# A change to a kernel

A Trainium2 kernel in raw Bass. Each change is traced through the code before it is run; then its result is given, and at the end why.

## The inputs

From the reference program:

~~~python
D_MODEL = 1024
BATCH = 1
SEQ = 256
DEPTH = 2
N_MIXERS = 2
D_FF = 2816
HG_HEADS = 8
HG_KEY = D_MODEL // HG_HEADS
HG_VAL = D_MODEL // HG_HEADS
HG_CHUNK = 64
FOX_HEADS = 16
FOX_HEAD_DIM = D_MODEL // FOX_HEADS
Q_BLOCK = 128
N_HG_LAYERS = (DEPTH + 1) // 2
N_FOX_LAYERS = DEPTH // 2
EPS = 1e-6
MASK_VALUE = -1e30
MIN_GATE = 1e-30
N_A_LAYERS = DEPTH // 2
N_B_LAYERS = DEPTH - N_A_LAYERS
CONV_WIDTH = 3
N_HEADS = 16
N_KV_GROUPS = 4
HEADS_PER_GROUP = N_HEADS // N_KV_GROUPS
HEAD_DIM = D_MODEL // N_HEADS
N_BRANCH = 3
CMP_BLOCK = 32
CMP_STRIDE = 16
CMP_HIDDEN = 2 * HEAD_DIM
SLC_BLOCK = 64
N_SELECT = 16
WINDOW = 512
N_BUCKETS = 32
MAX_EXACT = N_BUCKETS // 2
MAX_DISTANCE = 4096
NEG = -1e30
BIG = 1e30
_drawn_inputs = setup_inputs
def setup_inputs(seed=0):
    out = dict(first_inputs(seed))
    for name, value in second_inputs(seed + 1).items():
        if name != "x":
            out[name + "_2"] = value
    return out
def setup_inputs(seed=0):
    import zlib
    import numpy as np
    out = dict(_drawn_inputs(seed))
    spreads = {}
    factors = {'fox_q_norm_g': 5.418,
     'fox_k_norm_g': 6.003,
     'ffn1_norm_2': 5.656,
     'ffn2_norm_2': 8.0,
     'attn_q_norm_2': 8.0,
     'kv_norm_2': 8.0,
     'k_norm_2': 8.0,
     'cmp_pe_k_2': 8.0,
     'cmp_pe_v_2': 27.456,
     'rel_bias_2': 4.354}
    for name, (base, spread) in spreads.items():
        noise = np.random.default_rng([zlib.crc32(name.encode()), seed]).standard_normal(out[name].shape)
        drawn = base * np.exp(spread * noise) if base else spread * noise
        out[name] = __import__('jax').numpy.asarray(drawn.astype(out[name].dtype))
    for name, factor in factors.items():
        out[name] = (out[name] * factor).astype(out[name].dtype)
    return out
~~~

## The kernel

This version passes the check below. Parts that the changes do not touch are left out, as marked.

~~~python
from contextlib import ExitStack
import numpy as np
import concourse.bass as bass
import concourse.mybir as mybir
from concourse.alu_op_type import AluOpType as ALU
ACT = mybir.ActivationFunctionType
AX = mybir.AxisListType
F32 = mybir.dt.float32
F32R = mybir.dt.float32r
I32 = mybir.dt.int32
P = 128
D = 1024
KT = D // P
T = 256
NT = T // P
# ... lines 16 to 18 left out
CW = 512
# ... lines 20 to 24 left out
DH = 64
GROUPS = 4
CMP_BLOCK, CMP_STRIDE = 32, 16
# ... lines 28 to 34 left out
G_NORM = 0
G_FFN1, G_MIX, G_FFN2 = 48, 64, 80
G_KV = 96
G_CONV = 104
G_LB = 128
G_FOXQ, G_FOXK, G_NSAQ, G_KN = 136, 137, 138, 139
# ... lines 41 to 44 left out
S_HGRN, S_FOX, S_CONV, S_KV, S_NSA = 1, 4, 7, 9, 11
S_FFN = [0, 2, 3, 5, 6, 8, 10, 12]
FFN_GAIN = [G_NORM, G_NORM + 16, G_NORM + 24, G_NORM + 40, G_FFN1, G_FFN2, G_FFN1 + 8, G_FFN2 + 8]
N0 = [sum(CHUNKS[k] for k in STAGES[:s]) for s in range(len(STAGES))]
N_ALL = sum(CHUNKS[k] for k in STAGES)
U = [0, 1, 3, 4, 5, 7, 8, 9, 11, 12, 13, 14, 16]
# ... lines 51 to 66 stand in the diff
hg_zero hg_sig hg_k hg_silu hg_f hg_mm hg_kq hg_pt hg_pa hg_v hg_silu_g hg_gg hg_pv hg_sq hg_rec hg_root hg_out
fx_set fx_gain fx_z fx_ln fx_lf fx_nct fx_nct_turned fx_cc fx_v fx_g fx_sig fx_sc fx_s fx_m fx_exp fx_turned fx_pt fx_pv
fx_scaled fx_gated
# ... lines 70 to 80 left out
    def wait_ge(self, sem, value):
        if value > self.met.get(sem.name, 0):
            self.e.wait_ge(sem, value)
            self.met[sem.name] = value
# ... lines 85 to 95 left out
        self.xt_hi_ = sb("xt_hi_", [P, KT, T], F32R)
        self.xt_lo_ = sb("xt_lo_", [P, KT, T], F32R)
        self.xg = sb("xt_full", [P, 2, CW])
# ... lines 99 to 108 left out
        self.ident = sb("ident", [P, P])
        self.gains = sb("gains", [P, G_ROWS])
        self.rstd_ = sb("rstd_", [P, NT])
        self.diag_ = sb("diag_", [P, NT, P])
# ... lines 113 to 121 left out
        self.bank = [self.ps(f"bank{t}") for t in range(2)]
        self.accs = [self.ps(f"acc{i}") for i in range(4)]
        self.tr = [self.ps(f"tr{i}") for i in range(2)]
# ... lines 125 to 142 left out
    def piece(self, tile, n, half, k=None):
# ... lines 144 to 175 left out
        self.cv_yy = self.area(2048, KT, T)
# ... lines 177 to 252 left out
def sp_program(g, sp):
    def chunk(n):
# ... lines 255 to 257 left out
        for half in range(2):
            sp.wait_ge(g.w_lo, 8 * (n - 1) + 4 * half + 4)
# ... lines 260 to 285 left out
    for t in range(NT):
        for half in range(2):
            cols = slice(half * CW, (half + 1) * CW)
            sp.wait_ge(g.x_new, 4 * X[-1] + 2 * t + half + 1)
# ... lines 290 to 301 stand in the diff
    for f in range(2 if feature_major else 1):
        c = slice((2 * t + f) * P, (2 * t + f + 1) * P)
# ... lines 304 to 311 stand in the diff
                mm(o, wh[:, par, k, c], g.xt_hi_[:, k, :], start=first, stop=False)
                mm(o, wh[:, par, k, c], g.xt_lo_[:, k, :], start=False, stop=False)
                last = mm(o, wl[:, par, k, c], g.xt_hi_[:, k, :], start=False, stop=end)
            else:
                o = out[:, 0:w]
                mm(o, g.xt_hi_[:, k, tok], wh[:, par, k, 0:w], start=first, stop=False)
                mm(o, g.xt_hi_[:, k, tok], wl[:, par, k, 0:w], start=False, stop=False)
                last = mm(o, g.xt_lo_[:, k, tok], wh[:, par, k, 0:w], start=False, stop=end)
    last.then_inc(g.prod, 1)
def act_split(g, act, n, half, k=None):
# ... lines 322 to 324 left out
    act.wait_ge(g.prod, 2 * (n - 2) + 2)
    w = g.source[n][1]
    raw = g.raw[:, half, :, 0:w] if k is None else g.raw[:, half, k, 0:w]
    act.e.activation(g.piece(g.wh, n, half, k), raw, ACT.Copy).then_inc(g.w_hi, 4 if k is None else 1)
def dve_split(g, dve, n, half, k=None):
# ... lines 330 to 334 left out
    dve.e.tensor_tensor(g.piece(g.wl, n, half, k), raw, g.piece(g.wh, n, half, k).bitcast(F32),
                        ALU.subtract).then_inc(g.w_lo, 4 if k is None else 1)
# ... lines 337 to 348 left out
def x_tile(g, t, k):
    return g.x[:, t, k * P:(k + 1) * P]
def pe_wait_x(g, pe, s, t, half):
    before = s - 2 if s > 0 and STAGES[s - 1] == "kv" else s - 1
    if s == 0:
        pe.wait_ge((g.x_in0, g.x_in1)[t], 16)
    elif STAGES[before] == "ffn":
        pe.wait_ge(g.x_new, 4 * X[before] + 2 * t + half + 1)
    else:
        pe.wait_ge(g.x_new, 4 * X[before] + 2 * half + t + 1)
def act_wait_x(g, act, s, t, half):
    before = s - 2 if s > 0 and STAGES[s - 1] == "kv" else s - 1
    if s == 0:
        act.wait_ge((g.x_in0, g.x_in1)[t], 16)
    elif STAGES[before] == "ffn":
# ... lines 364 to 386 stand in the diff
        act_wait_x(g, act, s, t, half)
        act.wait_ge(g.squares, 4 * s + 2 * t + half)
        act.e.activation(g.sq[:], g.x[:, t, half * CW:(half + 1) * CW], ACT.Square,
                         accum_out=g.sums[:, t, half:half + 1]).then_inc(g.squares, 1)
def act_root(g, act, s, t):
    act.wait_ge(g.ms, 2 * s + t + 1)
# ... lines 393 to 460 stand in the diff
            ins.then_inc(g.turned, 1)
def act_turn_o(g, act, u, n):
    for t in range(NT):
        for half in range(2):
# ... lines 465 to 478 stand in the diff
            if c:
                pe.wait_ge(g.x_new, 4 * X[s] + t + 1)
            pe_product(g, pe, n + c, t, g.bank[t], u, both=both)
# ... lines 482 to 484 left out
def dve_out(g, dve, s, n):
    for c in range(2):
        def read(t):
            cols = slice(c * CW, (c + 1) * CW)
            dve.wait_ge(g.prod, 2 * (n + c) + t + 1)
            dve.e.tensor_tensor(g.x[:, t, cols], g.bank[t][:], g.x[:, t, cols], ALU.add).then_inc(g.x_new, 1)
        elementwise_chunk(g, dve, dve_split, n + c, read)
def pe_ffn(g, pe, f, slot=None, chunks=1):
# ... lines 493 to 497 left out
    def turn(c):
        if c == 0 and f == 0:
            pe.wait_ge(g.other_gains, 1)
        for t in range(NT):
            pe.wait_ge(g.h, 22 * f + 2 * c + t + 1)
        pe.wait_ge(g.ht_lo, 12 * f + c)
        for i in range(FC // P):
            for t in range(NT):
                at = i * NT + t
                ins = pe.e.transpose(g.tr[0][:, at * P:(at + 1) * P], g.h_[:, t, i * P:(i + 1) * P], g.ident[:])
        ins.then_inc(g.h_turned, 1)
# ... lines 509 to 566 left out
def act_ffn(g, act, f, slot=None, first=None, loads=None, chunks=1):
# ... lines 568 to 578 left out
    def turn(c):
        act.wait_ge(g.h_turned, 12 * f + c + 1)
        used_out(c)
        act.e.activation(g.hth[:], g.tr[0][:].rearrange("p (i n) -> p i n", n=P), ACT.Copy).then_inc(g.ht_hi, 1)
    for c in range(NCH):
        def read(t):
            act.wait_ge(g.prod, 2 * (n0 + c) + t + 1)
            act.wait_ge(g.rstd, 2 * s + t + 1)
            act.wait_ge(g.h, 22 * f + 2 * (c - 1) + t + 1)
            act.e.activation(g.silu_[:, t, :], g.bank[t][:, 0:FC], ACT.Silu,
                             scale=g.rstd_[:, t:t + 1]).then_inc(g.silu, 1)
        if c:
            act.wait_ge(g.landed_out, 16 * (m_of(f, c - 1) + 1))
            used_out(c - 1)
# ... lines 593 to 599 stand in the diff
        act.wait_ge(g.landed_out, 16 * (m_of(f, c) + 1))
        act.e.activation(g.oh[:, i], g.raw_out[:, i], ACT.Copy).then_inc(g.wo_hi, 1)
        act.wait_ge(g.h_turned, 12 * f + c + i + 1)
        act.e.activation(g.hth[:, i * NT:(i + 1) * NT], g.tr[i][:, 0:T].rearrange("p (i n) -> p i n", n=P),
                         ACT.Copy).then_inc(g.ht_hi, 1)
# ... lines 605 to 611 stand in the diff
                            ALU.subtract).then_inc(g.ht_lo, 1)
    for c in range(NCH):
        def read(t):
            dve.wait_ge(g.silu, 22 * f + 2 * c + t + 1)
            dve.wait_ge(g.h_turned, 12 * f + c)
            dve.wait_ge(g.rstd, 2 * s + t + 1)
            dve.e.scalar_tensor_tensor(g.h_[:, t, :], g.bank[t][:, FC:2 * FC], g.rstd_[:, t:t + 1], g.silu_[:, t, :],
                                       ALU.mult, ALU.mult).then_inc(g.h, 1)
        if c:
            dve.wait_ge(g.wo_hi, 2 * m_of(f, c - 1) + 2)
# ... lines 622 to 628 stand in the diff
        dve.e.tensor_tensor(g.ol[:, i], g.raw_out[:, i], g.oh[:, i].bitcast(F32), ALU.subtract).then_inc(g.wo_lo, 1)
        dve.wait_ge(g.ht_hi, 12 * f + c + i + 1)
        pair = slice(i * NT, (i + 1) * NT)
        dve.e.tensor_tensor(g.htl[:, pair], g.tr[i][:, 0:T].rearrange("p (i n) -> p i n", n=P),
                            g.hth[:, pair].bitcast(F32), ALU.subtract).then_inc(g.ht_lo, 1)
    for t in range(NT):
        for half in range(2):
            cols, a = slice(half * CW, (half + 1) * CW), 2 * t + half
            dve.wait_ge(g.acc, 4 * f + a + 1)
            dve.e.scalar_tensor_tensor(g.x[:, t, cols], g.accs[a][:], 0.5, g.x[:, t, cols], ALU.mult,
                                       ALU.add).then_inc(g.x_new, 1)
def pool_conv(g, pool):
    for i in range(4):
        pool.wait_ge(g.x_new, 4 * X[S_CONV - 1] + i + 1)
    pool.e.memset(g.cv_uu[:, :, 0:2], 0.0).then_inc(g.cv_zero, 1)
def pe_conv(g, pe):
# ... lines 645 to 658 left out
    pe_out(g, pe, S_CONV, U_CONV_Z, n0 + 6, both=True)
def act_conv(g, act):
    n0 = N0[S_CONV]
    act_turn_x(g, act, S_CONV)
    for c in range(6):
        def read(t):
            if c < 2:
                n = 2 * c + t
                act.wait_ge(g.prod, 2 * (n0 + c) + t + 1)
                act.e.activation(g.cv_uu[:, 2 * n:2 * n + 2, 2:], g.bank[t][:].rearrange("p (f n) -> p f n", f=2),
                                 ACT.Copy).then_inc(g.cv_c, 1)
        elementwise_chunk(g, act, act_split, n0 + c, read)
# ... lines 671 to 681 stand in the diff
            n = 2 * (c % 2) + t
            pair, banked = slice(2 * n, 2 * n + 2), g.bank[t][:].rearrange("p (f n) -> p f n", f=2)
            if c in (2, 3):
                dve.wait_ge(g.prod, 2 * (n0 + c) + t + 1)
                dve.wait_ge(g.cv_c, n + 1)
                dve.wait_ge(g.cv_zero, 1)
                dve.e.tensor_tensor(u[:, pair, 2:], banked, u[:, pair, 2:], ALU.mult).then_inc(g.cv_u, 1)
                dve.wait_ge(g.cv_u, n + 1)
                for k in range(2 * n, 2 * n + 2):
                    tap = [g.gains[:, G_CONV + j * KT + k:G_CONV + j * KT + k + 1] for j in range(3)]
                    at = dve.step(dve.e.tensor_scalar(y[:, k], u[:, k, 0:T], tap[0], None, ALU.mult))
                    dve.wait_ge(g.own_dve, at)
                    at = dve.step(dve.e.scalar_tensor_tensor(y[:, k], u[:, k, 1:T + 1], tap[1], y[:, k], ALU.mult, ALU.add))
                    dve.wait_ge(g.own_dve, at)
                    dve.e.scalar_tensor_tensor(y[:, k], u[:, k, 2:T + 2], tap[2], y[:, k], ALU.mult,
                                               ALU.add).then_inc(g.cv_y, 1)
            elif c in (4, 5):
                dve.wait_ge(g.prod, 2 * (n0 + c) + t + 1)
                dve.wait_ge(g.cv_y, 2 * n + 2)
# ... lines 701 to 709 stand in the diff
        pool.wait_ge(g.x_new, 4 * X[S_HGRN - 1] + i + 1)
    pool.e.memset(g.hg_scores[:], 0.0).then_inc(g.hg_zero, 1)
# ... lines 712 to 784 left out
def act_hgrn(g, act):
# ... lines 786 to 788 left out
    def step(i):
# ... lines 790 to 793 left out
        for tile in range(NT if level == 7 else 1):
# ... lines 795 to 798 left out
            if level == 7:
                act.e.activation(pt[0:m, grp, tile].rearrange("p (h n) -> p h n", h=4)[:, :, m:],
                                 acc[0:m, 0:4 * m].rearrange("p (h n) -> p h n", h=4), ACT.Copy).then_inc(g.hg_pa, 1)
            else:
                act.e.activation(pt[:, grp, 2], acc[:], ACT.Copy).then_inc(g.hg_pa, 1)
    def values(grp, t):
# ... lines 805 to 807 left out
        act.e.activation(g.sq[:], g.accs[a][:], ACT.Square).then_inc(g.hg_sq, 1)
# ... lines 809 to 813 left out
    for c in range(8):
        def read(t):
            i = c % 2
            n = 2 * i + t
            act.wait_ge(g.prod, 2 * (n0 + c) + t + 1)
            src = g.bank[t][:].rearrange("p (f n) -> p f n", f=2)
            if c < 2:
                act.e.activation(g.prods[1][:, 2 * n:2 * n + 2], src, ACT.Sigmoid).then_inc(g.hg_sig, 1)
                act.e.activation(g.hg_kk[:, 2 * n:2 * n + 2], src, ACT.Sigmoid, scale=-1.0).then_inc(g.hg_sig, 1)
            elif c < 4:
                act.e.activation(g.hg_qq[:, 2 * n:2 * n + 2], src, ACT.Silu).then_inc(g.hg_silu, 1)
            elif c < 6:
                act.e.activation(g.hg_vv[:, t, i * CW:(i + 1) * CW], g.bank[t][:], ACT.Copy).then_inc(g.hg_v, 1)
# ... lines 827 to 831 left out
    act_turn_o(g, act, U_HGRN_O, n0 + 8)
    act_out(g, act, n0 + 8)
# ... lines 834 to 840 stand in the diff
        hs = slice(4 * grp, 4 * grp + 4)
        m = 2 ** (level - 1) if level else 0
        if level < 8:
            dve.wait_ge(g.hg_mm, hg_mm_at(i, 1))
        if level == 0:
            dve.wait_ge(g.hg_f, 4)
            dve.e.tensor_tensor(qq[:, hs], qq[:, hs], prods[1][:, hs], ALU.mult).then_inc(g.hg_kq, 1)
        elif level < 8:
# ... lines 849 to 862 left out
            dve.e.tensor_tensor(half(qq[:, hs], 1), half(qq[:, hs], 1), other(0), ALU.mult).then_inc(g.hg_kq, 1)
        if level <= 6:
            for tile in range(NT):
# ... lines 866 to 869 left out
                dve.e.copy_predicated(
                    pt[:, grp, tile].rearrange("p (h n) -> p h n", h=4), mask,
                    g.accs[2 * ((i + 1) % 2) + tile][:].rearrange("p (h n) -> p h n", h=4)).then_inc(g.hg_pt, 1)
    sums = g.small[:, 0, 0:2].rearrange("p a n -> p (a n)")[:, 0:16]
    ms, r = g.small[:, 0, 2], g.small[:, 0, 3]
# ... lines 875 to 928 left out
        ins = pe.e.transpose(g.tr[t][:, i * P:(i + 1) * P], src(i), g.ident[:])
    ins.then_inc(g.hr_turned, 1)
def act_turn_heads(g, act, j, dst, gain):
    act.wait_ge(g.hr_turned, j + 1)
    act.e.activation(dst, g.tr[j % 2][:].rearrange("p (i n) -> p i n", i=4), ACT.Copy,
                     scale=g.gains[:, gain:gain + 1]).then_inc(g.hr_done, 1)
# ... lines 935 to 943 left out
def dve_head_squares(g, dve, j, heads):
    t = j % 2
    ss, ms = (g.small[:, t, i, 0:heads] for i in range(2))
# ... lines 947 to 954 left out
        ins = dve.e.tensor_tensor(o, src.rearrange("p (h d) -> p h d", h=heads),
                                  g.small[:, j % 2, 2, 0:heads].unsqueeze(2).to_broadcast([P, heads, DH]), ALU.mult)
# ... lines 957 to 986 left out
def pe_fox(g, pe):
    n0, u = N0[S_FOX], U[S_FOX]
    pe_turn_x(g, pe, S_FOX)
    turn = lambda j: pe_turn_heads(g, pe, J_FOX + j, lambda i: g.fx_tmp[
# ... lines 991 to 1006 left out
        ins = mm(o, lo[:, k], g.xt_hi_[:, k, :], start=False, stop=(k == KT - 1))
# ... lines 1008 to 1072 left out
def act_fox(g, act):
# ... lines 1074 to 1077 left out
    def turn(j):
        c = j // 2
        dst, gain = (g.fx_qt, G_FOXQ) if c < 2 else (g.fx_kt, G_FOXK)
        act_turn_heads(g, act, J_FOX + j, dst[:, 4 * (c % 2):4 * (c % 2) + 4, (j % 2) * P:(j % 2 + 1) * P], gain)
# ... lines 1082 to 1092 left out
    act.wait_ge(g.own_act, act.step(act.e.activation(e, e, ACT.Exp, scale=-1.0)))
# ... lines 1094 to 1101 left out
    def turn_p(i):
# ... lines 1103 to 1106 left out
        act.e.activation(g.fx_ptb[:, i % 2, 0:n], g.tr[0][:, 0:n], ACT.Copy).then_inc(g.fx_pt, 1)
    slot = fx_slots(scores, turn_p, lambda i: None, lambda: None)
    for c in range(4, 8):
        def read(t):
            i = c % 2
            act.wait_ge(g.prod, 2 * (n0 + c) + t + 1)
            if c < 6:
                act.e.activation(g.fx_vv[:, t, i * CW:(i + 1) * CW], g.bank[0][:], ACT.Copy).then_inc(g.fx_v, 1)
                return
            cols = g.fx_gate[:, t, i * CW:(i + 1) * CW]
            if i == 0:
                act.e.activation(cols, g.bank[0][:], ACT.Copy).then_inc(g.fx_g, 1)
                return
            if t == 0:
                act.wait_ge(g.fx_g, 2)
                for tile in range(NT):
                    first = g.fx_gate[:, tile, 0:CW]
                    act.e.activation(first, first, ACT.Sigmoid).then_inc(g.fx_sig, 1)
            act.e.activation(cols, g.bank[0][:], ACT.Sigmoid).then_inc(g.fx_g, 1)
        if c == 5:
            act.wait_ge(g.fx_nct_turned, 1)
            act.e.activation(g.fx_ccb, g.tr[0][:, 0:NT * FOX_HEADS].rearrange("p (t h) -> p t h", t=NT), ACT.Copy,
                             scale=-1.0).then_inc(g.fx_cc, 1)
        elementwise_chunk(g, act, act_split, n0 + c, read, (lambda j: slot((c - 5) * 2 * KT + j)) if c >= 5 else None,
                          by_tile=c >= 5)
    act_turn_o(g, act, U_FOX_O, n0 + 8)
    act_out(g, act, n0 + 8)
# ... lines 1134 to 1140 stand in the diff
    for c in range(4):
        def read(t):
            j = 2 * c + t
# ... lines 1144 to 1154 left out
    dve.e.scalar_tensor_tensor(z, z, 0.0, e, ALU.min, ALU.subtract).then_inc(g.fx_lf, 1)
# ... lines 1156 to 1167 left out
    def normalise():
# ... lines 1169 to 1171 left out
        for t in range(NT):
            for half in range(2):
                r = g.fx_den[:, t, 8 * half:8 * half + 8].unsqueeze(2).to_broadcast([P, 8, DH])
                dve.e.tensor_tensor(tmp[:, t, half * CW:(half + 1) * CW].rearrange("p (h d) -> p h d", h=8),
                                    g.accs[2 * t + half][:].rearrange("p (h d) -> p h d", h=8), r,
                                    ALU.mult).then_inc(g.fx_scaled, 1)
    slot = fx_slots(scores, lambda i: None, lambda i: None, normalise)
    for c in range(4, 8):
        def read(t):
            if c < 7:
                return
            for half in range(2):
# ... lines 1184 to 1189 left out
                dve.e.tensor_tensor(tmp[:, t, cols], tmp[:, t, cols], g.fx_gate[:, t, cols],
                                    ALU.mult).then_inc(g.fx_gated, 1)
        if c == 5:
            dve.wait_ge(g.fx_lf, 1)
            dve.wait_ge(g.own_dve, dve.step(dve.e.tensor_scalar(z, z, -1.0, None, ALU.mult)))
            dve.wait_ge(g.fx_set, 2)
            dve.e.tensor_tensor_scan(g.fx_nc[0:H], g.fx_ones[0:H], z, 0.0, ALU.mult, ALU.add).then_inc(g.fx_nct, 1)
# ... lines 1197 to 1200 left out
def act_kv_loads(g, act):
    t = g.t
    for i in range(4):
        act.wait_ge(g.x_new, 4 * X[S_FFN[5] - 1] + i + 1)
# ... lines 1205 to 1210 left out
def pool_kv(g, pool):
    for i in range(4):
        pool.wait_ge(g.x_new, 4 * X[S_FFN[5] - 1] + i + 1)
# ... lines 1214 to 1218 left out
def pool_cmp_bias(g, pool):
    pool.wait_ge(g.tb_in, 16 * (P // COPIES))
    pool.wait_ge(g.kv_set, 2)
    for t in range(NT):
        first = T - P * t + CMP_BLOCK - 1 - P
        n = (T - 1 - first) // CMP_STRIDE + 1
        pool.e.tensor_copy(g.cb[:, t, :, 0:n], g.tb[:, :, first:first + CMP_STRIDE * (n - 1) + 1:CMP_STRIDE]
                           ).then_inc(g.kv_cb, 1)
def pe_bias_slot(g, pe, j):
# ... lines 1228 to 1233 stand in the diff
def act_bias_slot(g, act, j):
    if j == 8:
        act.wait_ge(g.kv_rows_mm, 1)
        act.e.activation(g.rows[0:NSA_HEADS], g.accs[0][0:NSA_HEADS, :], ACT.Copy).then_inc(g.kv_rows, 1)
        act.wait_ge(g.kv_rows, 1)
        act.e.dma_start(g.bias_rows.rearrange("c h w -> h c w"),
                        g.rows[0:NSA_HEADS].unsqueeze(1).to_broadcast([NSA_HEADS, COPIES, REL_W])).then_inc(g.bias_wrote, 16)
# ... lines 1241 to 1269 left out
        ins = pe.e.matmul(o, g.w1[rows, i], b[rows, :, b0:b0 + n, i % 16], start=(i == 0), stop=(i == CMP_BLOCK - 1))
    if i == CMP_BLOCK - 1:
        ins.then_inc(g.kv_hidden, 1)
def act_kv(g, act):
    n0 = N0[S_KV]
    act_turn_x(g, act, S_KV)
    for c in range(3):
        def read(t):
            j = 2 * (c - 1) + t
            if c == 0:
                act.wait_ge(g.prod, 2 * n0 + t + 1)
                act.wait_ge(g.bias_wrote, 16)
                act.e.activation(g.kv0[:, 2 * t:2 * t + 2], g.bank[t][:].rearrange("p (f n) -> p f n", f=2),
                                 ACT.Copy).then_inc(g.kv_kv0, 1)
# ... lines 1284 to 1286 left out
            act.wait_ge(g.prod, 2 * (n0 + c) + t + 1)
            act.e.activation(g.vv[:, c - 1, t, :, 0:DH], g.bank[t][:, GROUPS * DH:CW].rearrange("p (g d) -> p g d", g=GROUPS),
                             ACT.Copy).then_inc(g.kv_vv, 1)
            act_head_rms(g, act, J_KV + j, g.bank[t][:, 0:GROUPS * DH], GROUPS)
# ... lines 1291 to 1297 stand in the diff
            if c == 0:
                return
            if j >= 2:
# ... lines 1301 to 1303 left out
        if c == 0:
            dve.wait_ge(g.kv_kv0, 2)
            for i in range(2):
                col = g.gains[:, G_PE + 16 * i:G_PE + 16 * i + 16].unsqueeze(1).to_broadcast([P, GROUPS * T // 16, 16])
                dve.e.tensor_tensor(g.blk[i].rearrange("p g (n j) -> p (g n) j", j=16),
                                    g.kv0.rearrange("p g (n j) -> p (g n) j", j=16), col, ALU.add).then_inc(g.kv_blk, 1)
# ... lines 1310 to 1316 stand in the diff
    elif j == 21:
        pe.wait_ge(g.kv_gelu, 2)
        for kv in range(2):
            for gr in range(GROUPS):
                i = kv * GROUPS + gr
                ins = pe.e.matmul(g.accs[0][0:n, i * DH:(i + 1) * DH], g.hid[:, kv, gr * n:(gr + 1) * n], g.w2[:, kv],
                                  start=True, stop=True)
        ins.then_inc(g.kv_out_mm, 1)
    elif j == 25:
        pe.wait_ge(g.kv_vc, 1)
        pe.wait_ge(g.kv_rows8, 1)
        pe.e.matmul(g.accs[1][:, 0:GROUPS * DH], g.rows8.rearrange("p h n -> p (h n)"),
# ... lines 1329 to 1369 left out
def dve_compress_slot(g, dve, j):
    n = NC_CMP
    if j == 21:
        ss, ms, r = (g.small[0:n, 0, i, 0:GROUPS] for i in range(3))
# ... lines 1374 to 1377 left out
        dve.wait_ge(g.own_dve, dve.step(dve.e.tensor_scalar(ms, ss, 1.0 / DH, EPS, ALU.mult, ALU.add)))
        dve.e.reciprocal(ss, ms).then_inc(g.kv_rec, 1)
# ... lines 1380 to 1383 left out
    elif j == 25:
# ... lines 1385 to 1387 left out
        for half in range(2):
            v4 = o.rearrange("p (g d) -> p g d", g=GROUPS)[:, 2 * half:2 * half + 2].unsqueeze(2).to_broadcast(
                [P, 2, 4, DH])
            dve.e.tensor_tensor(g.vcb[:, half].rearrange("p (g h d) -> p g h d", g=2, h=4), v4, mask,
                                ALU.mult).then_inc(g.kv_vcb, 1)
    elif j == 29:
        dve.wait_ge(g.kv_kct, 3)
        dve.e.scalar_tensor_tensor(
            g.kct2[0:DH, :, 1, 0:n], g.tr[1][0:DH, 0:GROUPS * NB_CMP].rearrange("p (g n) -> p g n", g=GROUPS)[:, :, 0:n],
            g.gains[0:DH, G_KN:G_KN + 1], g.kct2[0:DH, :, 0, 0:n].bitcast(F32), ALU.mult, ALU.subtract).then_inc(g.kv_kct, 1)
# ... lines 1398 to 1403 left out
def ns_part(time, part, stack, scores, turn, values):
    for do, lag in ((values, 4), (turn, 3)) if part == 0 else ((scores, 1), (stack, 0)):
# ... lines 1406 to 1411 left out
    return (g.hth, g.htl)[h // 2 % 2][:].rearrange("p (i a) n -> p i (a n)", i=2)[:, h % 2]
def ns_keys(split):
# ... lines 1414 to 1420 stand in the diff
    return mm(out[:], g.xt_lo_[:, k, tok], g.wh[:, n % 2, k, :], start=False, stop=k == KT - 1)
def pe_nsa(g, pe):
    H, n0, u = NSA_HEADS, N0[S_NSA], U[S_NSA]
    tmp = g.ns_tmp
    score, turned, pv = (g.accs[0], g.accs[1]), (g.tr[0], g.accs[2]), g.accs[3]
    pe_turn_x(g, pe, S_NSA)
# ... lines 1427 to 1435 left out
        ins = mm(o, lo[:, k], g.xt_hi_[:, k, :], start=False, stop=(k == KT - 1))
# ... lines 1437 to 1472 left out
    def turn(h):
        for t in range(NT):
            pe.wait_ge(g.ns_exp, 2 * h + t + 1)
            pe.wait_ge(g.ns_pt, 2 * (h - 1) + t + 1)
            if h == 0:
                pe.wait_ge(g.ns_gates, 1)
            if h >= 8:
                pe.wait_ge(g.ns_cpt, 1)
            n = (t + 1) * P
            for br in range(2):
                for b in range(t + 1):
                    ins = pe.e.transpose(turned[t][:, br * n + b * P:br * n + (b + 1) * P],
                                         g.ns_p[h % 2][t][:, br, b * P:(b + 1) * P], g.ident[:])
            ins.then_inc(g.ns_turned, 1)
# ... lines 1487 to 1505 left out
    def c_values(half, banks):
        pe.wait_ge(g.kv_vcb, 2)
        pe.wait_ge(g.ns_cpt, half + 1)
        for t in range(NT):
            pe.e.matmul(banks[t][:], g.cpt[:, t], g.vcb[:, half], start=True, stop=True).then_inc(g.ns_cpv, 1)
    def turn_o(half, banks):
        for t in range(NT):
            pe.wait_ge(g.ns_co, 2 * half + t + 1)
            for k in range(4):
                at = half * CW + k * P
                ins = pe.e.transpose(banks[t][:, k * P:(k + 1) * P], tmp[:, t, at:at + P], g.ident[:])
            ins.then_inc(g.turned, 1)
    out = [(c, t) for c in range(2) for t in range(NT)]
    out_bank = [g.bank[0], g.bank[1], g.accs[0], g.accs[1]]
# ... lines 1520 to 1526 stand in the diff
            pe.wait_ge(g.ns_co, 4)
        ins = pe_out_k(g, pe, n0 + 2 + c, t, k, out_bank[i], U_NSA_O)
        if k == KT - 1:
            ins.then_inc(g.prod, 1)
    def part(time, half):
# ... lines 1532 to 1535 left out
        if (time, half) == (20, 0):
            c_values(1, (g.tr[1], g.accs[1]))
# ... lines 1538 to 1550 left out
        for half in range(2):
# ... lines 1552 to 1561 left out
def act_nsa(g, act):
# ... lines 1563 to 1569 left out
    def root(t0, t1):
# ... lines 1571 to 1582 left out
    act.e.activation(g.gt, g.accs[0][0:3 * NSA_HEADS, 0:T], ACT.Sigmoid).then_inc(g.ns_gt, 1)
    def stack(h):
# ... lines 1585 to 1588 left out
        for odd in range(2):
            high = slice(DH * odd, DH * odd + DH)
            act.e.activation(ns_queries(g, h + odd)[0:DH], g.tr[1][high, 0:T], ACT.Copy,
                             scale=g.gains[0:DH, G_NSAQ:G_NSAQ + 1]).then_inc(g.ns_qh, 1)
# ... lines 1593 to 1599 left out
    def turn(h):
        for t in range(NT):
            act.wait_ge(g.ns_turned, 2 * h + t + 1)
            act.wait_ge(g.ns_pv, h)
            act.e.activation(g.ns_pt_[t].rearrange("p b n -> p (b n)"), (g.tr[0], g.accs[2])[t][:, 0:2 * (t + 1) * P],
                             ACT.Copy).then_inc(g.ns_pt, 1)
# ... lines 1606 to 1608 left out
    def c_turn(half):
        act.wait_ge(g.ns_cturned, half + 1)
        act.wait_ge(g.ns_cpv, 2 * half)
        act.e.activation(g.cpt.rearrange("p t n -> p (t n)"), g.tr[0][:, 0:T], ACT.Copy).then_inc(g.ns_cpt, 1)
    def turn_o(half, banks):
        for t in range(NT):
# ... lines 1615 to 1621 stand in the diff
            act.e.activation(g.gates.rearrange("p t h b -> p (t h b)"), g.tr[0][:, 0:NT * 3 * NSA_HEADS],
                             ACT.Copy).then_inc(g.ns_gates, 1)
        ns_part(time, half, lambda h: None, lambda h: None, turn, lambda h: None)
        ns_part(time, half, stack, lambda h: None, lambda h: None, lambda h: None)
        ns_part(time, half, lambda h: None, scores, lambda h: None, lambda h: None)
        if (time, half) == (8, 1):
            root(2, 4)
        if (time, half) in ((9, 0), (18, 0)):
            c_exp(time // 18)
        if (time, half) in ((10, 1), (19, 1)):
# ... lines 1632 to 1636 left out
        for half in range(2):
# ... lines 1638 to 1642 left out
    for half in range(2):
        act_split(g, act, n0 + 4, half)
# ... lines 1645 to 1651 stand in the diff
    def heads(j, bank):
        i, t = j // 2, j % 2
# ... lines 1654 to 1658 left out
    dve.e.tensor_tensor(ns_keys(g.ol)[0:DH], g.kt[0:DH], ns_keys(g.oh)[0:DH].bitcast(F32),
                        ALU.subtract).then_inc(g.ns_klo, 1)
# ... lines 1661 to 1663 left out
    def stack(h):
        if h % 2:
            return
        for odd in range(2):
            q = ns_queries(g, h + odd)
            dve.wait_ge(g.ns_qh, h + odd + 1)
            dve.e.scalar_tensor_tensor(q[DH:P], g.tr[1][DH * odd:DH * odd + DH, 0:T], g.gains[0:DH, G_NSAQ:G_NSAQ + 1],
                                       q[0:DH].bitcast(F32), ALU.mult, ALU.subtract).then_inc(g.ns_ql, 1)
# ... lines 1672 to 1685 left out
    def values(h):
# ... lines 1687 to 1691 left out
        dve.wait_ge(g.own_dve, dve.step(dve.e.tensor_tensor(coef, coef, gates[:, :, h, 1:3], ALU.mult)))
        dve.wait_ge(g.ns_o, h - 1)
        dve.e.tensor_tensor(g.ob[:, h % 2], pv[:, :, :, 0:DH],
                            coef.unsqueeze(3).to_broadcast([P, NT, 2, DH]), ALU.mult).then_inc(g.ns_ob, 1)
    def c_softmax(half):
# ... lines 1697 to 1699 left out
        dve.e.tensor_tensor(g.ns_c, g.ns_c, mx.unsqueeze(3).to_broadcast([P, NT, 8, NB_CMP]),
                            ALU.subtract).then_inc(g.ns_csub, 1)
    def c_gates(half):
# ... lines 1703 to 1706 left out
        for t in range(NT):
            at = dve.step(dve.e.scalar_tensor_tensor(sm[:, t], sm[:, t], g.rowmask[:, t:t + 1], gates[:, t, hs, 0],
                                                     ALU.mult, ALU.mult))
        dve.wait_ge(g.own_dve, at)
        dve.e.tensor_tensor(g.ns_c, g.ns_c, sm.unsqueeze(3).to_broadcast([P, NT, 8, NB_CMP]),
                            ALU.mult).then_inc(g.ns_cp, 1)
    def c_values(half, banks):
        dve.wait_ge(g.ns_o, 8 * half + 8)
        for t in range(NT):
            cols = tmp[:, t, half * CW:(half + 1) * CW]
            dve.wait_ge(g.ns_cpv, 2 * half + t + 1)
# ... lines 1718 to 1727 stand in the diff
                heads(2 + t, g.bank[t])
        if (time, half) in ((9, 0), (18, 0)):
            c_softmax(time // 18)
        if (time, half) in ((9, 1), (18, 1)):
# ... lines 1732 to 1740 left out
        for half in range(2):
# ... lines 1742 to 1747 left out
    def add(i, bank):
        c, t = i // 2, i % 2
        cols = slice(c * CW, (c + 1) * CW)
        dve.wait_ge(g.prod, 2 * (n0 + 2) + i + 1)
        dve.e.tensor_tensor(g.x[:, t, cols], bank[:], g.x[:, t, cols], ALU.add).then_inc(g.x_new, 1)
# ... lines 1753 to 1778 left out
    for half in range(2):
# ... lines 1780 to 1952 left out
~~~

## The check

Each version is built for the chip and then run in the instruction-level simulator with its race detector on. The run must end, and the outputs must be finite and agree with the reference within bounds. A version can fail by a data race, a semaphore race, a deadlock, NaN or inf, wrong values, a read of memory that it has not written, or a refusal by the build. The simulator fills memory that was never written with NaN and refuses most reads of bytes that still belong to an earlier tile. The race detector takes semaphore waits and drains, with what follows from them, as order. Queue order serves between TensorE's matmuls and transposes, except in the row-tile case below; on another engine it does not order a compute instruction's write after an earlier compute instruction's read, whatever the distance. It also counts as data races, when nothing orders them, two engines on one PSUM bank and 32-partition quadrant, reads included; two matmuls from different row tiles of one tiling mode into one bank and quadrant; and two Pool instructions in which different Q7 cores both read or both write the same 16 partitions, the cores being counted from each operand's start partition. A wait on an engine's compute instruction covers its earlier compute instructions. Most reads of SBUF or PSUM bytes last written under another tensor's name are refused, padding included.

## Change 1, to the kernel above

~~~diff
--- before.py
+++ after.py
@@ -51,16 +51,31 @@
 U_HGRN_O, U_FOX_O, U_CONV_Z, U_NSA_O = 2, 6, 10, 15
 X = [0, 1, 2, 3, 4, 5, 6, 7, 8, None, 9, 10, 11]
 DIAG = {S_HGRN: 0, S_FOX: 1, S_CONV: 2, S_KV: 3, S_NSA: 4}
+GAIN = {**dict(zip(S_FFN, FFN_GAIN)), S_HGRN: G_NORM + 8, S_FOX: G_NORM + 32, S_CONV: G_MIX, S_KV: G_KV,
+        S_NSA: G_MIX + 8}
+BY_K = (S_HGRN, S_CONV, S_KV)
 M_FOX, M_NSA = 3 * NCH, 7 * NCH + 1
 def m_of(f, c):
     return f * NCH + c + (f >= 3) + (f >= 7)
+def turn_order(s):
+    if s in BY_K:
+        return [(t, k) for k in range(KT) for t in range(NT)]
+    return [(t, k) for t in range(NT) for k in range(KT)]
+def pieces_for(u, t, k, feature_major, both):
+    if both:
+        return 8 * (k // 4) + 8
+    if u not in U:
+        return 8 * t + 4 * (k // 4) + 4
+    if U.index(u) in BY_K:
+        return 2 * k + (2 if feature_major else t + 1)
+    return 8 * (1 if feature_major else t) + k + 1
 def turned_before(u):
     return u - (u > U_CONV_Z)
 J_FOX, J_KV, J_NSA = 0, 8, 12
 SEMAPHORES = """
 first_in x_in0 x_in1 consts_in arena_in rel_in bias_wrote tb_in stored landed0 landed1 landed_out
 w_hi w_lo prod wo_hi wo_lo second acc narrow_mm
-turned scaled xt_hi xt_lo squares ms root rstd diag x_new
+turned xt_hi xt_lo squares ms root rstd diag x_new
 first_gains other_turned other_gains lb_e lower_bound
 silu h h_turned ht_hi ht_lo
 hr_sq hr_rec hr_root hr_normed hr_turned hr_done
@@ -290,12 +305,9 @@
             sp.e.dma_start(o[:, t, cols], g.x[:, t, cols]).then_inc(g.stored, 16)
     sp.wait_ge(g.stored, 64)
 def pe_product(g, pe, n, t, out, u, w=CW, feature_major=False, slot=None, both=False):
-    def operands(half):
-        pe.wait_ge(g.w_lo, 8 * n + 4 * half + 4)
-        if both:
-            pe.wait_ge(g.xt_lo, 4 * u + 2 * half + 2)
-        else:
-            pe.wait_ge(g.xt_lo, 4 * u + 2 * (1 if feature_major else t) + half + 1)
+    def operands(k):
+        pe.wait_ge(g.w_lo, 8 * n + 4 * (k // 4) + 4)
+        pe.wait_ge(g.xt_lo, 16 * u + pieces_for(u, t, k, feature_major, both))
     wh, wl, par = g.wh, g.wl, n % 2
     tok = slice(t * P, (t + 1) * P)
     mm = pe.e.matmul
@@ -304,8 +316,8 @@
         for k in range(KT):
             if slot and k:
                 slot(t * KT + k)
-            if f == 0 and k % 4 == 0:
-                operands(k // 4)
+            if f == 0:
+                operands(k)
             first, end = k == 0, k == KT - 1
             if feature_major:
                 o = out[:, f * T:(f + 1) * T]
@@ -364,23 +376,23 @@
         act.wait_ge(g.x_new, 4 * X[before] + 2 * t + half + 1)
     else:
         act.wait_ge(g.x_new, 4 * X[before] + 2 * half + t + 1)
+def x_turned(g, s, t, k):
+    a = 2 if s == S_FFN[7] else 0
+    bank = (g.tr[0], g.tr[1], g.accs[a], g.accs[a + 1])[2 * t + k % 2]
+    return bank[:, k // 2 * P:(k // 2 + 1) * P]
 def pe_turn_x(g, pe, s):
-    u = U[s]
     for t in range(NT):
         for half in range(2):
-            if t:
-                pe.wait_ge(g.scaled, 4 * s + half + 1)
             pe_wait_x(g, pe, s, t, half)
             if s in DIAG:
                 pe.wait_ge(g.diag, 2 * DIAG[s] + t + 1)
             elif s == 0:
                 pe.wait_ge(g.first_gains, 2)
-            for k in range(4):
-                o = g.tr[half][:, k * P:(k + 1) * P]
+            for k in range(4 * half, 4 * half + 4):
                 if s in DIAG:
-                    ins = pe.e.matmul(o, x_tile(g, t, 4 * half + k), g.diag_[:, t, :], start=True, stop=True)
+                    ins = pe.e.matmul(x_turned(g, s, t, k), x_tile(g, t, k), g.diag_[:, t, :], start=True, stop=True)
                 else:
-                    ins = pe.e.transpose(o, x_tile(g, t, 4 * half + k), g.ident[:])
+                    ins = pe.e.transpose(x_turned(g, s, t, k), x_tile(g, t, k), g.ident[:])
             ins.then_inc(g.turned, 1)
 def act_squares(g, act, s, t):
     for half in range(2):
@@ -393,68 +405,55 @@
     act.wait_ge(g.squares, 4 * s + 2 * t + 2)
     act.e.activation(g.sums[:, t, 3:4], g.sums[:, t, 1:2], ACT.Sqrt, scale=1.0 / D,
                      bias=g.sums[:, t, 2:3]).then_inc(g.root, 1)
+def act_norm(g, act, s):
+    for t in range(NT):
+        act_squares(g, act, s, t)
+    for t in range(NT):
+        act_root(g, act, s, t)
 def act_turn_x(g, act, s, first=None):
     u, free = U[s], 2 * N0[s]
-    deferred = s not in DIAG
     act.step(act.e.activation(g.sums[:, 0, 4:5], g.ident[:, 0:1], ACT.Sqrt))
-    if not deferred:
-        act_squares(g, act, s, 0)
-        act_root(g, act, s, 0)
-    for t in range(NT):
-        if deferred:
+    if s in DIAG:
+        for t in range(NT):
             act_squares(g, act, s, t)
-        elif t == 0:
-            act_squares(g, act, s, 1)
-            act_root(g, act, s, 1)
-        for half in range(2):
-            act.wait_ge(g.scaled, 4 * s + 2 * t + half + 1)
-            act.wait_ge(g.prod, free)
-            act.e.activation(g.xt_hi_[:, 4 * half:4 * half + 4, t * P:(t + 1) * P],
-                             g.xg[:, half, :].rearrange("p (k n) -> p k n", k=4), ACT.Copy).then_inc(g.xt_hi, 1)
-        if first and t == 0:
+            act_root(g, act, s, t)
+    act.wait_ge(g.prod, free)
+    for i, (t, k) in enumerate(turn_order(s)):
+        act.wait_ge(g.turned, 4 * turned_before(u) + 2 * t + 2)
+        if k >= 2:
+            act.wait_ge(g.xt_lo, 16 * u + turn_order(s).index((t, k - 2)) + 1)
+        act.e.activation(g.xt_hi_[:, k, t * P:(t + 1) * P], x_turned(g, s, t, k), ACT.Copy,
+                         scale=g.gains[:, GAIN[s] + k:GAIN[s] + k + 1]).then_inc(g.xt_hi, 1)
+        if first and (t, k) == (0, KT - 1):
             first()
-    if deferred:
-        for t in range(NT):
-            act_root(g, act, s, t)
 def dve_ms(g, dve, s, t):
     dve.wait_ge(g.squares, 4 * s + 2 * t + 2)
     dve.e.tensor_scalar(g.sums[:, t, 2:3], g.sums[:, t, 0:1], 1.0 / D, EPS, ALU.mult, ALU.add).then_inc(g.ms, 1)
     dve.wait_ge(g.root, 2 * s + t + 1)
     dve.e.reciprocal(g.rstd_[:, t:t + 1], g.sums[:, t, 3:4]).then_inc(g.rstd, 1)
-def dve_turn_x(g, dve, s, gain, first=None):
+def dve_norm(g, dve, s):
+    for t in range(NT):
+        dve_ms(g, dve, s, t)
+def dve_turn_x(g, dve, s, first=None):
     u = U[s]
-    def norm(t):
-        dve_ms(g, dve, s, t)
-        dve.wait_ge(g.rstd, 2 * s + t + 1)
-        dve.e.tensor_scalar(g.diag_[:, t, :], g.ident[:], g.rstd_[:, t:t + 1], None, ALU.mult).then_inc(g.diag, 1)
     if s in DIAG:
-        norm(0)
-    for t in range(NT):
-        for half in range(2):
-            dve.wait_ge(g.turned, 4 * turned_before(u) + 2 * t + half + 1)
-            if t:
-                dve.wait_ge(g.xt_lo, 4 * u + half + 1)
-            by = g.gains[:, gain + 4 * half:gain + 4 * half + 4].unsqueeze(2).to_broadcast([P, 4, P])
-            dve.e.tensor_tensor(g.xg[:, half, :].rearrange("p (k n) -> p k n", k=4),
-                                g.tr[half][:].rearrange("p (k n) -> p k n", k=4), by, ALU.mult).then_inc(g.scaled, 1)
-        if s in DIAG and t == 0:
-            norm(1)
-        for half in range(2):
-            dve.wait_ge(g.xt_hi, 4 * u + 2 * t + half + 1)
-            dve.wait_ge(g.scaled, 4 * s + 2 * t + half + 1)
-            place = slice(4 * half, 4 * half + 4), slice(t * P, (t + 1) * P)
-            dve.e.tensor_tensor(g.xt_lo_[:, place[0], place[1]], g.xg[:, half, :].rearrange("p (k n) -> p k n", k=4),
-                                g.xt_hi_[:, place[0], place[1]].bitcast(F32), ALU.subtract).then_inc(g.xt_lo, 1)
-        if first and t == 0:
+        for t in range(NT):
+            dve_ms(g, dve, s, t)
+            dve.wait_ge(g.rstd, 2 * s + t + 1)
+            dve.e.tensor_scalar(g.diag_[:, t, :], g.ident[:], g.rstd_[:, t:t + 1], None, ALU.mult).then_inc(g.diag, 1)
+    for i, (t, k) in enumerate(turn_order(s)):
+        dve.wait_ge(g.xt_hi, 16 * u + i + 1)
+        place = g.xt_hi_[:, k, t * P:(t + 1) * P].bitcast(F32)
+        dve.e.scalar_tensor_tensor(g.xt_lo_[:, k, t * P:(t + 1) * P], x_turned(g, s, t, k),
+                                   g.gains[:, GAIN[s] + k:GAIN[s] + k + 1], place, ALU.mult,
+                                   ALU.subtract).then_inc(g.xt_lo, 1)
+        if first and (t, k) == (0, KT - 1):
             first()
-    if s not in DIAG:
-        for t in range(NT):
-            dve_ms(g, dve, s, t)
 def pe_turn_o(g, pe, u, src, ready):
     for t in range(NT):
         for half in range(2):
             if t:
-                pe.wait_ge(g.xt_lo, 4 * u + half + 1)
+                pe.wait_ge(g.xt_lo, 16 * u + 4 * half + 4)
             pe.wait_ge(*ready(t))
             for k in range(4):
                 ins = pe.e.transpose(g.tr[half][:, k * P:(k + 1) * P], src(t, 4 * half + k), g.ident[:])
@@ -465,14 +464,14 @@
             act.wait_ge(g.turned, 4 * turned_before(u) + 2 * t + half + 1)
             act.wait_ge(g.prod, 2 * n)
             act.e.activation(g.xt_hi_[:, 4 * half:4 * half + 4, t * P:(t + 1) * P],
-                             g.tr[half][:].rearrange("p (k n) -> p k n", k=4), ACT.Copy).then_inc(g.xt_hi, 1)
+                             g.tr[half][:].rearrange("p (k n) -> p k n", k=4), ACT.Copy).then_inc(g.xt_hi, 4)
 def dve_turn_o(g, dve, u):
     for t in range(NT):
         for half in range(2):
-            dve.wait_ge(g.xt_hi, 4 * u + 2 * t + half + 1)
+            dve.wait_ge(g.xt_hi, 16 * u + 8 * t + 4 * half + 4)
             place = slice(4 * half, 4 * half + 4), slice(t * P, (t + 1) * P)
             dve.e.tensor_tensor(g.xt_lo_[:, place[0], place[1]], g.tr[half][:].rearrange("p (k n) -> p k n", k=4),
-                                g.xt_hi_[:, place[0], place[1]].bitcast(F32), ALU.subtract).then_inc(g.xt_lo, 1)
+                                g.xt_hi_[:, place[0], place[1]].bitcast(F32), ALU.subtract).then_inc(g.xt_lo, 4)
 def pe_out(g, pe, s, u, n, both=False):
     for c in range(2):
         for t in range(NT):
@@ -593,7 +592,7 @@
             act.e.activation(g.oh[:], g.raw_out[:], ACT.Copy).then_inc(g.wo_hi, 2)
         slot_c = (lambda j: slot(2 * KT * c + j)) if slot and c < chunks else None
         elementwise_chunk(g, act, act_split, n0 + c, read, slot_c, by_tile=bool(slot_c),
-                          between=(lambda: turn(c - 1)) if c else None)
+                          between=(lambda: turn(c - 1)) if c else (lambda: act_norm(g, act, s)))
     c = NCH - 1
     for i in range(FC // P):
         act.wait_ge(g.second, 20 * f + 18 + i + 1)
@@ -605,7 +604,7 @@
 def dve_ffn(g, dve, f, slot=None, first=None, chunks=1):
     s = S_FFN[f]
     n0 = N0[s]
-    dve_turn_x(g, dve, s, FFN_GAIN[f], first)
+    dve_turn_x(g, dve, s, first)
     def turn(c):
         dve.wait_ge(g.ht_hi, 12 * f + c + 1)
         dve.e.tensor_tensor(g.htl[:], g.tr[0][:].rearrange("p (i n) -> p i n", n=P), g.hth[:].bitcast(F32),
@@ -622,7 +621,7 @@
             dve.e.tensor_tensor(g.ol[:], g.raw_out[:], g.oh[:].bitcast(F32), ALU.subtract).then_inc(g.wo_lo, 2)
         slot_c = (lambda j: slot(2 * KT * c + j)) if slot and c < chunks else None
         elementwise_chunk(g, dve, dve_split, n0 + c, read, slot_c, by_tile=bool(slot_c),
-                          between=(lambda: turn(c - 1)) if c else None)
+                          between=(lambda: turn(c - 1)) if c else (lambda: dve_norm(g, dve, s)))
     c = NCH - 1
     for i in range(FC // P):
         dve.wait_ge(g.wo_hi, 2 * m_of(f, c) + i + 1)
@@ -671,11 +670,11 @@
     for n in range(4):
         act.wait_ge(g.cv_z, n + 1)
         act.wait_ge(g.prod, 2 * (n0 + 6))
-        act.e.activation(g.xt_hi_[:, 2 * n:2 * n + 2], g.cv_yy[:, 2 * n:2 * n + 2], ACT.Copy).then_inc(g.xt_hi, 1)
+        act.e.activation(g.xt_hi_[:, 2 * n:2 * n + 2], g.cv_yy[:, 2 * n:2 * n + 2], ACT.Copy).then_inc(g.xt_hi, 4)
     act_out(g, act, n0 + 6)
 def dve_conv(g, dve):
     n0 = N0[S_CONV]
-    dve_turn_x(g, dve, S_CONV, G_MIX)
+    dve_turn_x(g, dve, S_CONV)
     y, u = g.cv_yy, g.cv_uu
     for c in range(6):
         def read(t):
@@ -701,9 +700,9 @@
                 dve.e.tensor_tensor(y[:, pair], y[:, pair], banked, ALU.mult).then_inc(g.cv_z, 1)
         elementwise_chunk(g, dve, dve_split, n0 + c, read)
     for n in range(4):
-        dve.wait_ge(g.xt_hi, 4 * U_CONV_Z + n + 1)
+        dve.wait_ge(g.xt_hi, 16 * U_CONV_Z + 4 * n + 4)
         dve.e.tensor_tensor(g.xt_lo_[:, 2 * n:2 * n + 2], y[:, 2 * n:2 * n + 2],
-                            g.xt_hi_[:, 2 * n:2 * n + 2].bitcast(F32), ALU.subtract).then_inc(g.xt_lo, 1)
+                            g.xt_hi_[:, 2 * n:2 * n + 2].bitcast(F32), ALU.subtract).then_inc(g.xt_lo, 4)
     dve_out(g, dve, S_CONV, n0 + 6)
 def pool_hgrn(g, pool):
     for i in range(4):
@@ -834,7 +833,7 @@
 def dve_hgrn(g, dve):
     n0 = N0[S_HGRN]
     kk, qq, pt, prods = g.hg_kk, g.hg_qq, g.hg_scores, g.prods
-    dve_turn_x(g, dve, S_HGRN, G_NORM + 8)
+    dve_turn_x(g, dve, S_HGRN)
     made = {}
     def step(i):
         level, grp = HG_STEPS[i]
@@ -1134,7 +1133,7 @@
 def dve_fox(g, dve):
     n0 = N0[S_FOX]
     H, tmp = FOX_HEADS, g.fx_tmp
-    dve_turn_x(g, dve, S_FOX, G_NORM + 32)
+    dve_turn_x(g, dve, S_FOX)
     dve_narrow(g, dve, M_FOX, H, g.oh, g.ol)
     gq = g.gains[:, G_FOXQ:G_FOXQ + 1]
     dve.e.tensor_scalar(gq, gq, DH ** -0.5, None, ALU.mult).then_inc(g.fx_gain, 1)
@@ -1228,6 +1227,7 @@
     rb = g.relb[0:REL_ROWS]
     if j == 8:
         pe.wait_ge(g.rel_in, 32)
+        pe.wait_ge(g.xt_lo, 16 * U[S_FFN[5]] + 16)
         pe.wait_ge(g.kv_set, 1)
         pe.e.matmul(g.accs[0][0:NSA_HEADS, :], rb, g.onehot[0:REL_ROWS], start=True,
                     stop=True).then_inc(g.kv_rows_mm, 1)
@@ -1291,7 +1291,7 @@
         elementwise_chunk(g, act, act_split, n0 + c, read)
 def dve_kv(g, dve):
     n0 = N0[S_KV]
-    dve_turn_x(g, dve, S_KV, G_KV)
+    dve_turn_x(g, dve, S_KV)
     for c in range(3):
         def read(t):
             j = 2 * (c - 1) + t
@@ -1310,7 +1310,7 @@
 def pe_compress_slot(g, pe, j):
     n = NC_CMP
     if j == 4:
-        pe.wait_ge(g.scaled, 4 * S_FFN[6] + 4)
+        pe.wait_ge(g.xt_lo, 16 * U[S_FFN[6]] + KT)
         pe_kv_turn(g, pe, 3)
     elif 8 <= j < 16:
         pe_hidden(g, pe, 16 + j)
@@ -1414,7 +1414,7 @@
     return split[:].rearrange("p a b -> p (a b)").rearrange("p (b g n) -> p b g n", b=2, g=GROUPS)
 def pe_out_k(g, pe, n, t, k, out, u):
     pe.wait_ge(g.w_lo, 8 * n + 4 * (k // 4) + 4)
-    pe.wait_ge(g.xt_lo, 4 * u + 2 * (k // 4) + t + 1)
+    pe.wait_ge(g.xt_lo, 16 * u + 8 * (k // 4) + 4 * t + 4)
     tok, mm = slice(t * P, (t + 1) * P), pe.e.matmul
     mm(out[:], g.xt_hi_[:, k, tok], g.wh[:, n % 2, k, :], start=k == 0, stop=False)
     mm(out[:], g.xt_hi_[:, k, tok], g.wl[:, n % 2, k, :], start=False, stop=False)
@@ -1520,7 +1520,7 @@
     def out_k(i, k):
         c, t = out[i]
         if k == 0 and i < 2:
-            pe.wait_ge(g.xt_lo, 4 * U_NSA_O + 2)
+            pe.wait_ge(g.xt_lo, 16 * U_NSA_O + 8)
         elif k == 0 and i == 2:
             pe.wait_ge(g.ns_csc, H)
         elif k == 0:
@@ -1615,7 +1615,7 @@
             act.wait_ge(g.turned, 4 * turned_before(U_NSA_O) + 2 * half + t + 1)
             act.wait_ge(g.prod, 2 * (n0 + 1) + 2)
             act.e.activation(g.xt_hi_[:, 4 * half:4 * half + 4, t * P:(t + 1) * P],
-                             banks[t][:].rearrange("p (k n) -> p k n", k=4), ACT.Copy).then_inc(g.xt_hi, 1)
+                             banks[t][:].rearrange("p (k n) -> p k n", k=4), ACT.Copy).then_inc(g.xt_hi, 4)
     def part(time, half):
         if (time, half) == (0, 0):
             act.wait_ge(g.ns_gt_turned, 1)
@@ -1645,7 +1645,7 @@
 def dve_nsa(g, dve):
     n0 = N0[S_NSA]
     tmp, gates = g.ns_tmp, g.gates
-    dve_turn_x(g, dve, S_NSA, G_MIX + 8)
+    dve_turn_x(g, dve, S_NSA)
     gq = g.gains[:, G_NSAQ:G_NSAQ + 1]
     dve.e.tensor_scalar(gq, gq, DH ** -0.5, None, ALU.mult).then_inc(g.ns_gain, 1)
     dve_narrow(g, dve, M_NSA, 3 * NSA_HEADS, g.hth, g.htl)
@@ -1718,10 +1718,10 @@
             dve.e.tensor_tensor(cols, banks[t][:], cols, ALU.add).then_inc(g.ns_co, 1)
     def turn_o(half, banks):
         for t in range(NT):
-            dve.wait_ge(g.xt_hi, 4 * U_NSA_O + 2 * half + t + 1)
+            dve.wait_ge(g.xt_hi, 16 * U_NSA_O + 8 * half + 4 * t + 4)
             place = slice(4 * half, 4 * half + 4), slice(t * P, (t + 1) * P)
             dve.e.tensor_tensor(g.xt_lo_[:, place[0], place[1]], banks[t][:].rearrange("p (k n) -> p k n", k=4),
-                                g.xt_hi_[:, place[0], place[1]].bitcast(F32), ALU.subtract).then_inc(g.xt_lo, 1)
+                                g.xt_hi_[:, place[0], place[1]].bitcast(F32), ALU.subtract).then_inc(g.xt_lo, 4)
     def part(time, half):
         if (time, half) == (9, 0):
             for t in range(NT):
~~~

### Trace

1. Inventory, in diff order.
- Tables `GAIN`, `BY_K`, `turn_order`, `pieces_for` are added; semaphore `scaled` is dropped.
- `pe_product`: `xt_lo` is counted 16 per unit and waited for at each k.
- `x_turned`/`pe_turn_x`: t=0 goes to tr[0], tr[1]; t=1 to accs[a], accs[a+1].
- `act_norm`, `act_turn_x`, `dve_norm`, `dve_turn_x`: ACT writes xt_hi_ and DVE xt_lo_, one 128-column piece at a time, from PSUM; `xg` is unused there.
- `act_turn_o`, `dve_turn_o`: increments of 4; `pe_turn_o`: new threshold.
- FFN: norms move into `between` of chunk 0.
- Conv z, calls of `dve_turn_x`, bias slot 8, compress slot 4, `pe_out_k`, NSA turn_o and out_k: new thresholds.

2. Tables. `U` has 13 entries and skips 2, 6, 10, 15, the four output units. Units 0 to 16 each must add 16. `turn_order` has 16 entries with +1 each. `act_turn_o` has 4 instructions of +4, and conv z has n=0..3 with +4. NSA turn_o runs half and t, also 4 times +4. Both xt_hi and xt_lo therefore reach 16(u+1) after each printed unit.

3. Does `pieces_for` name the right piece? In t-major order piece (t,k) is number 8t+k+1. For feature-major products the last needed is (1,k), 9+k, and the code gives 8+k+1. In BY_K order (t,k) is number 2k+t+1, and feature-major needs 2k+2. At k=7 that is 16. For turn_o outputs (u not in U) the order is t, half: t=1, k=5 gives 8+4+4=16. Conv z with `both`: k=0..3 needs n=0,1, which is 8; k=4..7 gives 16. NSA order is half, t: 8·half+4t+4 agrees. Every count is exact.

4. PSUM between ACT and DVE. For s=0, ACT reads (0,0) in tr[0] and (0,1) in tr[1]; DVE reads (0,0) after xt_hi 1. ACT (0,2) would share tr[0] with DVE (0,0), but `if k >= 2` waits for xt_lo 1. ACT (0,3) waits for 2, and at the end (1,7) waits for index(1,5)+1 = 14. At t=1, k=0 the bank is accs[a], which no t=0 piece uses. In BY_K, (1,2) has index 5 and waits for index(1,0)+1 = 2. DVE piece i waits for xt_hi i+1, so its bank has been left by ACT, and ACT's next use waits for DVE. The Trainium skill's PSUM page counts two readers of one bank and quadrant as a collision; these waits exclude that.

5. PE against those readers. ACT waits for turned 2t+2, both halves of t, which write both banks of t. PE may then be writing t=1, but in accs. The removed `scaled` wait guarded reuse of tr at t=1, and there is no such reuse now.

6. Are accs free at t=1? After an FFN, t=1 half 0 waits for x_new 3, so DVE has read accs[0] and accs[1] (counts 1, 2). After NSA, out_bank uses accs[0], accs[1] for i=2,3; at t=1 half 0 only x_new 2 has been waited for. That would collide, but a=2 for S_FFN[7]=12 selects accs[2], accs[3]. PE reaches this turn after NSA's own earlier uses of them: x_new 2 follows the DVE reads of accs[3] in its stream, and ACT's reads of accs[2] count in ns_pt, which PE waits for (32 for the last head). After hgrn and fox x_new values come after accs have been drained into turn_o; after conv they come after the reads of accs in conv's own turn of x.

7. Who overwrites these banks next? The FFN turn into tr[0] waits for h, which needs both products; their last wait is 16u+16. Down-projection into accs comes later. Bias slot 8 writes accs[0] and now waits for 16·11+16. Compress slot 4 writes tr[1] (3 % 2 in the same scheme) and waits for 16·13+8, all t=0 pieces; stage 10 is not in BY_K, so those are the first eight. DVE and ACT reach these counts before their slots, so no cycle forms. Slots 21 and 25 lie in chunk 1. Which bank `pe_hidden` accumulates in across the stage border is left out.

8. Is there an unconverted threshold? The narrow products in `pe_fox` and `pe_nsa` read `lo` with xt_hi_ over all tokens, and NSA's goes into accs[0], also a turn bank. Their waits (991 to 1006, 1427 to 1435) are left out. An old `4 * u` there would pass early; no printed line shows one.

9. Gains. ACT is a new reader. At s=0 PE waits for first_gains 2 before turned, and ACT waits for turned. Later rows: PE waits for other_gains before h_turned of f=0, which ACT waits for. The pointer operand is [P,1] fp32, legal. DVE's `scalar_tensor_tensor` has one PSUM tensor, one SBUF tensor and an SBUF pointer, all starting at partition 0.

10. Overwrite of xt_hi_/xt_lo_: ACT waits for prod 2·N0[s] before its first write, and DVE writes only after xt_hi. The earlier products are finished.

11. Norm in `between`. ACT: squares, then root waits for ms; DVE: ms waits for squares, reciprocal waits for root. Could ACT's `read` wait for rstd before ACT's own root? The order inside `elementwise_chunk` is left out. For c>0 the same place holds turn(c-1). DVE's read(c) waits for h_turned 12f+c, and its htl must be ready for the second products, so either placement is possible for that work; the printed lines show no cycle. Both engines place the norm symmetrically. sums reuse is covered: ACT waited for ms, DVE for root. x is rewritten at the stage end, by DVE after it waited for squares.

12. Values: hi is the rounded gain·x and lo is gain·x − hi, as before; rstd still enters through diag or at silu. Space does not grow.

13. Forecast: every printed count, bank handover and overwrite closes. The riskiest new access is the t=1 turn into accs, closed by x_new 3 and by a=2 after NSA. What remains is the unseen narrow waits, the bank of `pe_hidden` and the place of `between`; a data race through those is the main alternative. A pass is expected.

Verdict before the run: it passes the check (chance of passing: 69 in 100).

### Result

The version passed the check. It also gave the right result on a Trainium2 chip.

## Why change 1 passed

A near version failed with a data race:

~~~text
PsumBankConflict: PSUM bank conflict (core 0): DVE READ(acc1) and the earlier PE WRITE(acc1) both use PSUM bank 3, partitions 0-31, and nothing orders them: the earlier instruction is PE instruction #9157 and engine DVE is only synchronized with PE instructions through #9145.
Prior Instruction I-17271 :  PE Matmult out=[dt.float32@acc1_set+128:[[512, 128], [1, 128]]] in=[dt.float32@ident_set:[[128, 128], [1, 128]], dt.float32@x_tok_set+1408:[[2048, 128], [1, 128]]] start_tensor_calc=True stop_tensor_calc=True is_transpose=True tile_size=(128, 128) tile_position=(0, 0)  update:S[turned]++1
[cut]
~~~

From that version to this one:

~~~diff
--- before.py
+++ after.py
@@ -377,6 +377,7 @@
     else:
         act.wait_ge(g.x_new, 4 * X[before] + 2 * half + t + 1)
-def x_turned(g, t, k):
-    bank = (g.tr[0], g.tr[1], g.accs[0], g.accs[1])[2 * t + k % 2]
+def x_turned(g, s, t, k):
+    a = 2 if s == S_FFN[7] else 0
+    bank = (g.tr[0], g.tr[1], g.accs[a], g.accs[a + 1])[2 * t + k % 2]
     return bank[:, k // 2 * P:(k // 2 + 1) * P]
 def pe_turn_x(g, pe, s):
@@ -390,7 +391,7 @@
             for k in range(4 * half, 4 * half + 4):
                 if s in DIAG:
-                    ins = pe.e.matmul(x_turned(g, t, k), x_tile(g, t, k), g.diag_[:, t, :], start=True, stop=True)
+                    ins = pe.e.matmul(x_turned(g, s, t, k), x_tile(g, t, k), g.diag_[:, t, :], start=True, stop=True)
                 else:
-                    ins = pe.e.transpose(x_turned(g, t, k), x_tile(g, t, k), g.ident[:])
+                    ins = pe.e.transpose(x_turned(g, s, t, k), x_tile(g, t, k), g.ident[:])
             ins.then_inc(g.turned, 1)
 def act_squares(g, act, s, t):
@@ -422,5 +423,5 @@
         if k >= 2:
             act.wait_ge(g.xt_lo, 16 * u + turn_order(s).index((t, k - 2)) + 1)
-        act.e.activation(g.xt_hi_[:, k, t * P:(t + 1) * P], x_turned(g, t, k), ACT.Copy,
+        act.e.activation(g.xt_hi_[:, k, t * P:(t + 1) * P], x_turned(g, s, t, k), ACT.Copy,
                          scale=g.gains[:, GAIN[s] + k:GAIN[s] + k + 1]).then_inc(g.xt_hi, 1)
         if first and (t, k) == (0, KT - 1):
@@ -444,5 +445,5 @@
         dve.wait_ge(g.xt_hi, 16 * u + i + 1)
         place = g.xt_hi_[:, k, t * P:(t + 1) * P].bitcast(F32)
-        dve.e.scalar_tensor_tensor(g.xt_lo_[:, k, t * P:(t + 1) * P], x_turned(g, t, k),
+        dve.e.scalar_tensor_tensor(g.xt_lo_[:, k, t * P:(t + 1) * P], x_turned(g, s, t, k),
                                    g.gains[:, GAIN[s] + k:GAIN[s] + k + 1], place, ALU.mult,
                                    ALU.subtract).then_inc(g.xt_lo, 1)
~~~

The sharpest risk is the t=1 turn at stage 12, just after NSA. NSA's last two output products sit in `accs[0]` and `accs[1]` (`out_bank`), and DVE's `add` for i=2 and i=3 reads them.

Before t=1 half 0, `pe_wait_x` has asked PE for x_new counts 1, 3 and 2 of that stage. Count 3 covers `accs[0]`; the `accs[1]` read is count 4, awaited only at half 1, yet k=1 and k=3 of half 0 would write `accs[1]`. `a = 2 if s == S_FFN[7] else 0` moves those turns to `accs[2]` and `accs[3]`, and PE, ACT and DVE all take the bank from the same function.

The near version used `accs[0]` and `accs[1]` at every stage. Its message has a PE transpose writing acc1 at +128 from x offset 1408, which is 1024+384, so t=1, k=3, with `turned` incremented. The unordered `DVE READ(acc1)` is likely the `add` for i=3.

The deciding rule, in the given check and the message, is that two engines on one PSUM bank and quadrant need an order. The Trainium skill's PSUM page supports it as a hardware collision. After an FFN, count 3 already covers the reads of both `accs[0]` and `accs[1]`. The change also passed on the chip.

The trace in hindsight. The forecast was right. Step 6 decided it, finding the NSA handover and `a=2`. Its words "only x_new 2 has been waited for" are false: t=0 half 1 already waited for 2·1+0+1 = 3, so `accs[0]` was free and only `accs[1]`, at count 4, was exposed. That is why the message names acc1. Step 7 on `pe_hidden`, step 8 on the narrow waits and step 11 on the place of `between` rested on left-out lines. The pass shows no checker fault from them in this version. Step 7's tr[1] for slot 4 and step 6's account of earlier uses of `accs[2]` and `accs[3]` were partly inferred.

To carry over. When a turn moves to PSUM banks that the previous stage used, match each bank's last read to the cumulative semaphore count awaited before the first write, for each kind of preceding stage.
